# A change to a kernel

A Trainium2 kernel in raw Bass. Each change is traced through the code before it is run; then its result is given, and at the end why.

## The inputs

From the reference program:

~~~python
D_MODEL = 1024
BATCH = 1
SEQ = 1024
DEPTH = 1
DEC_BATCH = 1
DEC_SEQ = 64
PAST_LEN = 256
CHUNK = 64
Q_BLOCK = 128
RET_HEADS = 4
RET_DK = 128
RET_DV = 256
MLA_HEADS = 8
Q_LORA = 512
KV_LORA = 256
NOPE_DIM = 128
ROPE_DIM = 64
V_DIM = 128
D_FF = ((8 * D_MODEL // 3 + 255) // 256) * 256
ROPE_BASE = 10000.0
EPS = 1e-6
RET_QK_W = RET_HEADS * RET_DK
RET_V_W = RET_HEADS * RET_DV
MLA_Q_W = MLA_HEADS * (NOPE_DIM + ROPE_DIM)
MLA_KV_W = MLA_HEADS * (NOPE_DIM + V_DIM)
MLA_V_W = MLA_HEADS * V_DIM
IN_W = 2 * RET_QK_W + 2 * RET_V_W + Q_LORA + KV_LORA + ROPE_DIM + 2 * D_MODEL
kernel_name = "retnet_mla_parallel_gated_stream_step"
_drawn_inputs = setup_inputs
def setup_inputs(seed: int = 0) -> dict:
    key = jax.random.key(seed)
    ks = jax.random.split(key, 24)
    f32 = jnp.float32
    def w(k, shape, fan_in):
        return jax.random.normal(k, shape, f32) * fan_in ** -0.5
    def gain(k, shape):
        return 1.0 + 0.02 * jax.random.normal(k, shape, f32)
    return {
        "x_prompt": jax.random.normal(ks[0], (BATCH, SEQ, D_MODEL), f32),
        "x_sample": jax.random.normal(ks[1], (DEC_BATCH, DEC_SEQ, D_MODEL), f32),
        "cache_ckv": jax.random.normal(ks[2], (DEPTH, DEC_BATCH, PAST_LEN, KV_LORA), f32),
        "cache_kpe": jax.random.normal(ks[3], (DEPTH, DEC_BATCH, PAST_LEN, ROPE_DIM), f32),
        "state_ret": 0.5 * jax.random.normal(ks[4], (DEPTH, DEC_BATCH, RET_HEADS, RET_DK, RET_DV), f32),
        "norm_mix_w": gain(ks[5], (DEPTH, D_MODEL)),
        "w_in": w(ks[6], (DEPTH, D_MODEL, IN_W), D_MODEL),
        "q_norm_w": gain(ks[7], (DEPTH, Q_LORA)),
        "w_uq": w(ks[8], (DEPTH, Q_LORA, MLA_Q_W), Q_LORA),
        "kv_norm_w": gain(ks[9], (DEPTH, KV_LORA)),
        "w_ukv": w(ks[10], (DEPTH, KV_LORA, MLA_KV_W), KV_LORA),
        "ret_gn_w": gain(ks[11], (DEPTH, RET_V_W)),
        "w_ret_o": w(ks[12], (DEPTH, RET_V_W, D_MODEL), RET_V_W),
        "w_mla_o": w(ks[13], (DEPTH, MLA_V_W, D_MODEL), MLA_V_W),
        "w_out": w(ks[14], (DEPTH, D_MODEL, D_MODEL), D_MODEL),
        "norm_ffn_w": gain(ks[15], (DEPTH, D_MODEL)),
        "w_gate_up": w(ks[16], (DEPTH, D_MODEL, 2 * D_FF), D_MODEL),
        "w_down": w(ks[17], (DEPTH, D_FF, D_MODEL), D_FF),
        "norm_final_w": gain(ks[18], (D_MODEL,)),
    }
def setup_inputs(seed=0):
    import zlib
    import numpy as np
    out = dict(_drawn_inputs(seed))
    spreads = {}
    factors = {'q_norm_w': 8.0,
     'kv_norm_w': 2.734,
     'ret_gn_w': 8.0,
     'norm_ffn_w': 4.03,
     'norm_final_w': 8.358,
     'cache_ckv': 2.794,
     'cache_kpe': 3.891}
    for name, (base, spread) in spreads.items():
        noise = np.random.default_rng([zlib.crc32(name.encode()), seed]).standard_normal(out[name].shape)
        drawn = base * np.exp(spread * noise) if base else spread * noise
        out[name] = __import__('jax').numpy.asarray(drawn.astype(out[name].dtype))
    for name, factor in factors.items():
        out[name] = (out[name] * factor).astype(out[name].dtype)
    return out
~~~

## The kernel

This version passes the check below. Parts that the changes do not touch are left out, as marked.

~~~python
from contextlib import ExitStack
import concourse.bass as bass
from concourse import mybir
F32 = mybir.dt.float32
F32R = mybir.dt.float32r
ALU = mybir.AluOpType
ACT = mybir.ActivationFunctionType
AX = mybir.AxisListType
P = 128
D_MODEL = 1024
SEQ = 1024
DEC = 64
# ... lines 13 to 15 left out
RH, DK, DV = 4, 128, 256
# ... lines 17 to 27 left out
HALF = TOK // 2
# ... lines 29 to 33 left out
X_OPENS, Y_OPENS, Z_OPENS = 0, 1, 3
FIRST_ORDER = (0, 3, 2, 1, 4, 5, 6)
OCTETS, STEPS, UNITS = 6, 7, 28
GATE_RET, GATE_A, GATE_B, BRANCH_RET, BRANCH_MLA, MIX_OUT = range(OCTETS)
# ... lines 38 to 43 left out
C21, C11, C22, C12 = range(4)
# ... lines 45 to 127 left out
def build(nc, a, o):
    with ExitStack() as ctx:
# ... lines 130 to 132 left out
        def sem(name):
            return ctx.enter_context(nc.semaphore(name))
# ... lines 135 to 138 left out
        TMP = 24576
# ... lines 140 to 150 left out
        half = at("half", CON + 1600, [1])
# ... lines 152 to 229 left out
        sq = [at(f"sq{i}", TMP + 4 * HALF * i, [HALF]) for i in range(4)]
# ... lines 231 to 352 left out
        so_low = sem("so_low")
# ... lines 354 to 365 left out
        m_sum = sem("m_sum")
        sm_out, SY_OUT, SM_OUT = x_in[0:STEPS], 48 + 64, 48 + 128
# ... lines 368 to 374 stand in the diff
        tw_sum = sem("tw_sum")
        tw_high = sem("tw_high")
# ... lines 377 to 388 left out
        y_out, Y_OUT = sm_out, [SM_OUT if s in (4, 6) else SY_OUT for s in range(STEPS)]
        s_sum_p = sem("s_sum_p")
        s_high = sem("s_high")
        s_low = sem("s_low")
# ... lines 393 to 468 left out
        def y_sum_at(e, name):
            return 4 * e + ("S3", "S1", "S2", "S4").index(name) + 1
# ... lines 471 to 476 left out
        def d_blocks(g, part_of):
            return slice(2 * part_of, min(2 * part_of + 2, DOWN_GROUPS[g]))
        def down_target(s):
            return (C11, C12, C22, C21, C11, C22, C12)[s]
        LAST_STEP = 2 * UNITS - 4
# ... lines 482 to 488 stand in the diff
            return (0, HALF) if c in (C11, C12) else (HALF, TOK)
        def tile_of(c, p):
            return p if c in (C21, C11) else p + 4
        def acc(c, p):
            c0, c1 = tail_of(c)
            return hg[:, tile_of(c, p), c0:c1]
# ... lines 495 to 500 left out
        def bm(c, p):
            return bm_pair(c, p // 2 * 2)[:, p % 2, :]
        def turn_of(o):
            return 0 if o == GATE_RET else 1
        def final_at(o, c, p):
            return 8 * turn_of(o) + (4 if c in (C11, C12) else 0) + p + 1
        def t_sum_at(o, name, p):
            return 16 * o + {"T3": 2 * p, "T2": 2 * p + 1, "T4": 8 + p, "T1": 12 + p}[name] + 1
        PIECE_OCTETS = (GATE_RET, BRANCH_RET, BRANCH_MLA, MIX_OUT)
# ... lines 510 to 515 left out
        def piece_number(o, i):
            return 16 * PIECE_OCTETS.index(o) + i + (EARLY if o in (BRANCH_MLA, MIX_OUT) else 0)
        def early_number(k):
            return 16 * PIECE_OCTETS.index(BRANCH_MLA) + k
# ... lines 520 to 525 left out
        def operand_turn(o, n):
            s, p = divmod(n, 4)
            if o == MIX_OUT and n in (7, 8):
                return STEPS * o + 3, n - 7
            if o == MIX_OUT and s == 2 or p not in (1, 2) or (o, s) == (MIX_OUT, STEPS - 1):
                return None
            return STEPS * o + s + 1, p - 1
        def operand_raw(j, part_of):
            p = 2 * part_of
            if loaded(j):
                return s_raw[j % 3][:, p:p + 2, :]
            s = j % STEPS
            c = (C11, C22, C11, C22, None, C21)[s]
# ... lines 539 to 550 stand in the diff
        def piece_quadrant(o, i):
            return ((C11, C12, C22, C21) if o == MIX_OUT else (C21, C11, C22, C12))[i // 4], i % 4
# ... lines 553 to 566 left out
        def acc_tiles(c, tiles):
            c0, c1 = tail_of(c)
            first = tile_of(c, 0)
            return hg[:, first + tiles.start:first + tiles.stop, c0:c1]
        def quadrant(c):
            c0, c1 = tail_of(c)
            return hg[:, tile_of(c, 0):tile_of(c, 0) + 4, c0:c1]
# ... lines 574 to 580 left out
        def ret_ahead(h):
# ... lines 582 to 584 left out
            ahead = {("Q", 1): n + 2, ("K", 0): n + 3, ("V", 0): n + 4}
# ... lines 586 to 603 left out
        def _(sp):
# ... lines 605 to 684 left out
            def operand_load(j):
                o, s = divmod(j, STEPS)
                source = (s_x, s_x, s_x, s_yg, s_ym, s_m)[o]
                if j > 2:
                    sp.wait_ge(oct_done, 4 * (j - 2))
                if source is s_m:
                    sp.wait_ge(sm_out[s], SM_OUT)
                elif source is s_yg:
                    sp.wait_ge(sm_out[s], SY_OUT)
                sp.dma_start(s_raw[j % 3][:, :, :], source[s]).then_inc(s_in[j % 3], 16)
            def piece_free(m):
                if m >= PIECES:
# ... lines 697 to 707 left out
                    else:
# ... lines 709 to 711 left out
                        elif u < 8:
                            sp.wait_ge(final_p, final_at(BRANCH_MLA, C11, u - 4))
                        elif u < 16:
                            sp.wait_ge(final_v, final_at(BRANCH_MLA, (C22, C12)[u // 4 - 2], u % 4))
                        else:
                            sp.wait_ge(o_copy, 12 * MIX_OUT + u - 15)
            def early_load(k):
                m = early_number(k)
                c, p = (C11, C12, C22)[k // 4], k % 4
# ... lines 721 to 723 left out
            def piece_load(o, i):
# ... lines 725 to 728 left out
                source = {GATE_RET: yr_spill[tile], BRANCH_RET: gate_spill[0, tile], BRANCH_MLA: gate_spill[1, tile],
                          MIX_OUT: a["x"][:, tile, :]}[o]
                piece_free(m)
                sp.dma_start(pieces[m % PIECES][:, :], source[:, c0:c1]).then_inc(piece_in[m % PIECES], 16)
            def first_loads(c):
                if c == 2:
                    sp.wait_ge(w_low, I_OCT)
                    for half in range(2):
                        row_load(0, 0, half)
                elif c == 5:
# ... lines 739 to 750 stand in the diff
                if o < OCTETS:
                    s, p = divmod(n, 4)
                    j = STEPS * o + s + 2
# ... lines 754 to 756 left out
                    if p == 0 and j < STEPS * OCTETS and loaded(j):
                        operand_load(j)
# ... lines 759 to 807 left out
                if late == MIX_OUT and m >= 12:
                    c, p = divmod(m - 12, 4)
                    sp.wait_ge(o_read, reads_until(MIX_OUT, m - 12))
# ... lines 811 to 813 left out
                    sp.dma_start(h_spill[tile_of(c, p), :, c0:c1], acc(c, p)).then_inc(h_out[p], 16)
# ... lines 815 to 825 left out
            def result_store(o, i, target):
                c, p = divmod(i, 4)
                c0, c1 = tail_of(c)
                sp.dma_start(target[tile_of(c, p), :, c0:c1], acc(c, p)).then_inc(c_out[c], 16)
            def operand_stores(o, p, steps):
                for s in steps:
# ... lines 832 to 838 left out
                    else:
                        sp.wait_ge(final_p if c in (C21, C11) else final_v, final_at(o, c, p))
# ... lines 841 to 847 left out
            def prep_load(q):
                if q:
                    sp.wait_ge(prep_out, 16 * STEPS * q)
# ... lines 851 to 872 left out
            for h in range(RH):
                for s in retention_steps(h):
                    if s[0] == "F":
                        items_ahead(*s[1:])
                    if s[0] == "B":
# ... lines 878 to 882 left out
                        if turn < 8 and at_turn == 3:
                            prep_store(turn, (1, 6))
                        if h == RH - 1 and s[1] in (2, 5):
                            first_loads(s[1])
                    if s == ("A", 8):
                        sp.wait_ge(state_f, 9 * h + 8)
                        sp.dma_start(o["state_p"][:, h, :], s_prompt[h % 2][:, :]).then_inc(state_out[h % 2], 16)
                    if s[0] == "Z":
                        n = 9 * h + s[1]
                        c0, c1 = s[1] * P, min(TOK, (s[1] + 1) * P)
                        if s[1] == 8:
                            sp.wait_ge(state_f, 9 * h + 9)
                            sp.dma_start(o["state_s"][:, h, :], s_sample[h % 2][:, :]).then_inc(state_out[h % 2], 16)
                        sp.wait_ge(zt_copy, n + 1)
                        for j in range(2):
                            sp.dma_start(yr_spill[2 * h + j, :, c0:c1],
                                         zt[n % 2][:, j, 0:c1 - c0]).then_inc(zt_out[n % 2], 16)
                        if n == 9 * RH - 3:
                            first_loads(7)
                if h + 2 < RH:
                    sp.wait_ge(state_out[h % 2], 32 * (h // 2 + 1))
                    state_load(h + 2)
            for octet in range(OCTETS):
                for n in range(UNITS):
                    octet_transfers(octet, n)
            octet_transfers(OCTETS, 0)
            sp.wait_ge(s_low, S2_AT)
# ... lines 910 to 915 left out
            def down_operand_load(j):
                g, s = divmod(j, STEPS)
# ... lines 918 to 920 left out
            def residual_load(c):
                c0, c1 = tail_of(c)
                first = tile_of(c, 0)
                sp.dma_start(quadrant(c), h_spill[first:first + 4, :, c0:c1].rearrange("t p c -> p t c")).then_inc(res_in[c], 16)
# ... lines 925 to 1004 left out
        def _(pe):
# ... lines 1006 to 1197 left out
            def octet_unit(o, s, p):
# ... lines 1199 to 1221 left out
                for half in range(2):
                    cols = slice(QUARTER * half, QUARTER * (half + 1))
                    for k in range(4):
                        if p == 0 and half == 0 and k % 2 == 0:
                            pe.wait_ge(so_low, 2 * j + k // 2 + 1)
# ... lines 1227 to 1278 left out
            def square_sums(src, upper):
                first = NORM_COLUMN + 5 * upper
                for a in range(5):
                    L = P if a < 4 else HALF - 4 * P
                    last = nc.tensor.matmul(ps[0:L, 7, first + a:first + a + 1], src[:, a * P:a * P + L], ones[:, 0:1],
                                            start=False, stop=True, skip_group_check=True)
                return last
# ... lines 1286 to 1295 left out
            for o in range(OCTETS):
                for s in range(STEPS):
# ... lines 1298 to 1302 left out
            def seven_products(pair):
                for j in FIRST_ORDER if pair == 0 else range(7):
# ... lines 1305 to 1311 stand in the diff
                        pe.wait_ge(root_done, ROOT_FFN + 2)
                    elif j == X_OPENS:
# ... lines 1314 to 1316 left out
                    elif j == Z_OPENS:
# ... lines 1318 to 1320 left out
                    th, tl, i = stationary[j]
                    out = bank_pair(name, pair)
# ... lines 1323 to 1328 stand in the diff
                                           j not in (X_OPENS, Y_OPENS, Z_OPENS))
                    last.then_inc(q_done, 1)
# ... lines 1331 to 1344 stand in the diff
            for pair in range(UP_PAIRS):
                seven_products(pair)
            def down_part(u, half):
                g, n = divmod(u, UNITS)
                s, p = divmod(n, 4)
                m, j = DOWN_GROUPS[g], STEPS * g + s
                hi, lo = d_weights(dw_hi, u), d_weights(dw_lo, u)
                cols = slice(QUARTER * half, QUARTER * (half + 1))
# ... lines 1353 to 1424 left out
        def _(act):
# ... lines 1426 to 1437 left out
            def x_squares(tiles):
                for t in tiles:
# ... lines 1440 to 1442 left out
                    nc.scalar.activation(dst[:, :], xt[:, t, :], ACT.Square).then_inc(squared, 1)
            def latent(j, groups=range(NG)):
                for g in groups:
# ... lines 1446 to 1453 left out
                    nc.scalar.activation(dst[:, c0:c1], src, ACT.Square).then_inc(c_high, 1)
# ... lines 1455 to 1543 left out
                (projection if what == "M" else ret_projection)(h, kind, g)
            def besides(n):
                if n >= 9 * RH - 5 and n != 9 * RH - 3 and n != 9 * RH - 2:
# ... lines 1547 to 1552 stand in the diff
                s, p = divmod(m, 4)
                if u < 4:
                    act.wait_ge(p_done, p_order["R", RH - 1, "K", NG - 1] + 1)
# ... lines 1556 to 1570 left out
            def operand_octet(j, part_of):
                blocks = slice(2 * part_of, 2 * part_of + 2)
                if loaded(j):
                    act.wait_ge(s_in[j % 3], 16 * loads_until(j))
                else:
                    act.wait_ge(oct_done, 4 * (j - 2))
                    name, p, o = (None, "S2", "S3", None, None, "S1", None)[j % STEPS], 2 * part_of + 1, BRANCH_MLA
                    if name:
                        act.wait_ge(m_sum, m_sum_at(o, name, p))
                    else:
                        c = (C11, C22)[j % STEPS // 3]
                        act.wait_ge(final_p if c == C11 else final_v, final_at(o, c, p))
                nc.scalar.activation(s_hi[j % 3][:, blocks, :], operand_raw(j, part_of), ACT.Copy).then_inc(so_high, 1)
# ... lines 1584 to 1676 left out
            def weights_high(pair, step):
                before = 7 * (pair - 1)
                if step == "A":
# ... lines 1680 to 1684 left out
                    else:
                        act.wait_ge(oct_done, UNITS * MIX_OUT + 20)
# ... lines 1687 to 1711 left out
            def quadrant_copy(o, c, p):
                u = UNITS * o + 4 * (C11, C12, C22).index(c) + p
                act.wait_ge(oct_done, u + 1)
                if u == 0:
                    act.wait_ge(prep_out, 16 * STEPS * 8)
# ... lines 1717 to 1722 left out
                if o == GATE_A:
                    act.wait_ge(final_p if c == C11 else final_v, final_at(GATE_RET, c, p))
# ... lines 1725 to 1728 left out
                nc.scalar.activation(quarters(acc(c, p)), octet_banks(o, p), ACT.Copy).then_inc(o_copy, 1)
            def gate_function(o, i):
                c, p = divmod(i, 4)
                function = ACT.Silu if o == GATE_RET else ACT.Sigmoid
                if c == C21:
                    act.wait_ge(oct_done, UNITS * o + 12 + p + 1)
                    if o == GATE_A:
                        act.wait_ge(final_p, final_at(GATE_RET, C21, p))
                    if o == GATE_B:
                        act.wait_ge(c_out[C21], 64)
                    nc.scalar.activation(quarters(acc(C21, p)), octet_banks(o, p), function).then_inc(c_act, 1)
                else:
                    act.wait_ge(o_read, reads_until(o, i))
                    nc.scalar.activation(acc(c, p), acc(c, p), function).then_inc(c_act, 1)
# ... lines 1743 to 1751 stand in the diff
                for bank, c0, c1 in ((6, 0, 2 * P), (7, 2 * P, HALF)):
                    ins = nc.scalar.activation(res_inv[:, first + c0:first + c1], ps[:, bank, 0:c1 - c0], ACT.Copy)
                ins.then_inc(root_done, 1)
            def residual_gain(i):
# ... lines 1756 to 1758 left out
                act.wait_ge(sq_done, i + 1)
                nc.scalar.activation(acc(c, p), acc(c, p), ACT.Copy, scale=gains[:, G_F + t:G_F + t + 1]).then_inc(h_gain, 1)
            def operand_high(j, src, blocks=slice(0, 4)):
                nc.scalar.activation(sx_hi[j][:, blocks, :], src, ACT.Copy).then_inc(s_high, 1)
            def first_operand_high(p):
                act.wait_ge(h_gain, 4 * C11 + p + 1)
                if p == 0:
                    act.wait_ge(o_copy, 12 * OCTETS)
                operand_high(0, acc(C11, p), p)
            for o in range(OCTETS):
                for n in range(UNITS):
                    g = UNITS * o + n
                    s, p = divmod(n, 4)
# ... lines 1772 to 1778 stand in the diff
                        gate_function(late, m - 12)
                    if late == MIX_OUT and m >= 12:
                        residual_square(m - 12)
                    late, m = divmod(g - 3, UNITS)
                    if late == MIX_OUT and m >= 12:
                        residual_gain(m - 12)
                    if o == MIX_OUT and 21 <= n < 25:
                        first_operand_high(n - 21)
                    if o == MIX_OUT and n == 21:
                        weights_high(0, "A")
                    if o == MIX_OUT and n == 25:
                        act.wait_ge(s_sum_p, S3_SUM_AT)
                        operand_high(4, s3_raw[:, :, :])
                    if s < 3 and o < MIX_OUT:
                        quadrant_copy(o, (C11, C12, C22)[s], p)
            weights_high(0, "B")
# ... lines 1795 to 1801 stand in the diff
            act.wait_ge(oct_done, UNITS * OCTETS)
            act.wait_ge(h_gain, 14)
            operand_high(1, acc_tiles(C12, slice(0, 2)), slice(0, 2))
# ... lines 1805 to 1822 left out
            def down_operand_high(j, part_of):
                blocks = d_blocks(j // STEPS, part_of)
                act.wait_ge(d_in[j % 3], D_IN + 16 * (j // 3 + 1))
                if j < 3 and part_of == 0:
                    act.wait_ge(q_done, 7 * (UP_PAIRS - 1) + (2, 6, 7)[j])
                nc.scalar.activation(d_hi[j % 3][:, blocks, :], d_raw[j % 3][:, blocks, :], ACT.Copy).then_inc(do_high, 1)
            def fin_square(dst, src):
                nc.scalar.activation(dst, src, ACT.Square).then_inc(fin_squared, 1)
# ... lines 1831 to 1848 left out
            def first_part(pair):
# ... lines 1850 to 1852 left out
                else:
                    act.wait_ge(sq_read, 1)
                part(p1, pair, "X")
            first_part(0)
            for pair in range(UP_PAIRS):
# ... lines 1858 to 1871 left out
                if pair == 0:
                    for tiles in (slice(0, 2), slice(2, 4)):
                        act.wait_ge(s_sum_p, S2_SUM_AT + tiles.stop)
# ... lines 1875 to 1950 left out
        def _(dve):
# ... lines 1952 to 1993 left out
            def x_sums(tiles):
                for t in tiles:
# ... lines 1996 to 1998 left out
                    nc.vector.tensor_tensor(x_sum[:, :], x_sum[:, :], square[t % 2][:, :], ALU.add).then_inc(summed, 1)
# ... lines 2000 to 2013 left out
            def latent_sum(total, j):
# ... lines 2015 to 2017 left out
                nc.vector.tensor_tensor(total[:, :], total[:, :], square[SQUARE_OF[j]][:, :], ALU.add).then_inc(summed, 1)
# ... lines 2019 to 2023 left out
            def variance(k, bank, width):
                dve.wait_ge(stat_done, 4 * k + 1)
                nc.vector.scalar_tensor_tensor(v_col[:, :], ps[:, bank, 0:TILES], 1.0 / width, eps_col[:, :],
                                               ALU.mult, ALU.add).then_inc(var_done, 1)
# ... lines 2028 to 2199 left out
            def first_octet_sums(p):
# ... lines 2201 to 2207 left out
                nc.vector.tensor_tensor(b11, t3, b11, ALU.add).then_inc(ot_sum, 1)
            def operand_octet_low(j, part_of):
                blocks = slice(2 * part_of, 2 * part_of + 2)
                dve.wait_ge(so_high, 2 * j + part_of + 1)
                low(s_lo[j % 3][:, blocks, :], operand_raw(j, part_of), s_hi[j % 3][:, blocks, :]).then_inc(so_low, 1)
# ... lines 2213 to 2224 left out
            for h in range(RH):
                gamma = 1.0 - 2.0 ** (-5.0 - h)
                for s in retention_steps(h):
# ... lines 2228 to 2239 left out
                    elif s[0] == "B":
                        state = s_prompt[h % 2] if c < 8 else s_sample[h % 2]
                        dve.wait_ge(u_done, n + 1)
                        nc.vector.scalar_tensor_tensor(state[:, :], state[:, :], gamma ** L, ps[:, 4, 0:DV],
                                                       ALU.mult, ALU.add).then_inc(state_f, 1)
# ... lines 2245 to 2251 left out
                    elif s[0] == "N":
# ... lines 2253 to 2256 left out
                                                rstd[0:L, n % 2, :], ALU.subtract, ALU.mult).then_inc(z_norm, 1)
                        if n == 9 * RH - 1:
# ... lines 2259 to 2264 stand in the diff
            def weights_low(pair, step):
                dve.wait_ge(tw_high, 5 * pair + 1 + ("A", "B", "C", "D3", "D4").index(step))
# ... lines 2267 to 2281 left out
            def result_read(o, c, p):
# ... lines 2283 to 2285 left out
                if c == C21 and o in GATES:
                    return
                dve.wait_ge(oct_done, u + 1)
                if c == C21 and o == MIX_OUT:
                    dve.wait_ge(m_sum, m_sum_at(BRANCH_MLA, "S1", p))
                    wait_piece(dve, o, 12 + p)
                    nc.vector.tensor_tensor(quarters(acc(C21, p)), bank, quarters(piece(o, 12 + p)[:, :]), ALU.add)\
                      .then_inc(o_read, 1)
                elif c == C21:
# ... lines 2295 to 2298 left out
                    if o == BRANCH_MLA:
                        dve.wait_ge(c_out[C21], 128)
# ... lines 2301 to 2307 left out
                else:
                    dve.wait_ge(o_copy, 12 * o + 4 * (C11, C12, C22).index(c) + p + 1)
                    nc.vector.tensor_tensor(quarters(acc(c, p)), bank, quarters(acc(c, p)), ALU.add).then_inc(o_read, 1)
            def result_scaled(c, p):
# ... lines 2312 to 2314 left out
                nc.vector.tensor_tensor(bm(c, p), acc(c, p), piece(BRANCH_RET, i)[:, :], ALU.mult).then_inc(m_gated, 1)
            def copy_scaled(k):
# ... lines 2317 to 2322 left out
                nc.vector.tensor_tensor(acc(c, p), acc(c, p), bm(c, p), ALU.add).then_inc(m_gated, 1)
            def features_final(o, c, p):
                i = 4 * c + p
                done = final_p if c in (C21, C11) else final_v
                if o == GATE_RET:
                    dve.wait_ge(c_act, i + 1)
                    wait_piece(dve, o, i)
                    nc.vector.tensor_tensor(bm(c, p), acc(c, p), piece(o, i)[:, :], ALU.mult).then_inc(done, 1)
                else:
                    dve.wait_ge(o_read, reads_until(o, i))
                    if c != C21:
                        dve.wait_ge(m_gated, 12 + 2 * (4 * (C11, C12, C22).index(c) + p) + 2)
                    term = bm(c, p) if c == C21 else piece(o, i)[:, :]
                    nc.vector.tensor_tensor(acc(c, p), acc(c, p), term, ALU.add).then_inc(done, 1)
            def residual_added(s, p):
# ... lines 2338 to 2342 left out
                if c == C22:
                    dve.wait_ge(so_low, 2 * (STEPS * o + 3) + p // 2 + 1)
                dve.wait_ge(m_sum, m_sum_at(BRANCH_MLA, "S4" if c == C12 else "S2", p))
                nc.vector.tensor_tensor(quarters(acc(c, p)), octet_banks(o, p),
                                        quarters(piece(o, 4 * s + p)[:, :]), ALU.add).then_inc(o_copy, 1)
            def first_sum(k):
                name, p = sum_of(k)
                if name == "S3":
                    dve.wait_ge(final_p, final_at(GATE_RET, C11, p))
# ... lines 2352 to 2364 left out
            def features_sums(o, name, p):
                if name == "S3":
                    dve.wait_ge(final_p, final_at(o, C11, p))
                    nc.vector.tensor_tensor(bm(C11, p), acc(C11, p), acc(C21, p), ALU.subtract).then_inc(m_sum, 1)
                elif name == "S1":
                    dve.wait_ge(final_v, final_at(o, C22, p))
                    nc.vector.tensor_tensor(bm(C21, p), acc(C21, p), acc(C22, p), ALU.add).then_inc(m_sum, 1)
                elif name == "S2":
                    dve.wait_ge(m_sum, m_sum_at(o, "S1", p))
                    nc.vector.tensor_tensor(bm(C22, p), bm(C21, p), acc(C11, p), ALU.subtract).then_inc(m_sum, 1)
                else:
                    dve.wait_ge(final_v, final_at(o, C12, p))
                    dve.wait_ge(m_sum, m_sum_at(o, "S2", p))
                    nc.vector.tensor_tensor(bm(C12, p), acc(C12, p), bm(C22, p), ALU.subtract).then_inc(m_sum, 1)
            def up_sums(name, p):
                if name == "S3":
                    dve.wait_ge(h_gain, 4 * C11 + p + 1)
                    if p == 0:
                        dve.wait_ge(ot_low, UNITS * MIX_OUT + 16)
                        dve.wait_ge(sm_out[6], SM_OUT)
                        dve.wait_ge(so_low, 2 * (STEPS * MIX_OUT + 2))
                    nc.vector.tensor_tensor(s3_raw[:, p, :], acc(C11, p), acc(C21, p), ALU.subtract).then_inc(s_sum_p, 1)
                elif name == "S1":
                    dve.wait_ge(h_gain, 4 * C22 + p + 1)
                    dve.wait_ge(s_sum_p, p + 1)
                    nc.vector.tensor_tensor(acc(C21, p), acc(C21, p), acc(C22, p), ALU.add).then_inc(s_sum_p, 1)
                elif name == "S2":
                    dve.wait_ge(s_sum_p, S3_SUM_AT + 2 * p + 1)
                    dve.wait_ge(s_low, p + 1)
                    nc.vector.tensor_tensor(acc(C11, p), acc(C21, p), acc(C11, p), ALU.subtract).then_inc(s_sum_p, 1)
                else:
                    dve.wait_ge(s_sum_p, S2_SUM_AT)
                    dve.wait_ge(s_low, (A12_AT - 2, A12_AT - 2, A12_AT - 1, A12_AT)[p])
                    nc.vector.tensor_tensor(acc(C12, p), acc(C12, p), acc(C11, p), ALU.subtract).then_inc(s_sum_p, 1)
            def operand_low(j, count, src, blocks=slice(0, 4)):
                dve.wait_ge(s_high, count)
                low(sx_lo[j][:, blocks, :], src, sx_hi[j][:, blocks, :]).then_inc(s_low, 1)
            def octet_sums_ahead(o, name, p):
# ... lines 2403 to 2408 left out
                else:
                    dve.wait_ge(ot_low, UNITS * o + p + 1)
                    dve.wait_ge(ot_sum, t_sum_at(o, "T3", p))
                    nc.vector.tensor_tensor(b11, t3, b11, ALU.add).then_inc(ot_sum, 1)
# ... lines 2413 to 2423 left out
            for o in range(OCTETS):
                for n in range(UNITS):
# ... lines 2426 to 2435 left out
                        weights_octet_low(g + 3)
                    late, m = divmod(g - 1, UNITS)
# ... lines 2438 to 2444 stand in the diff
                    if late == BRANCH_MLA and m >= 12:
                        features_final(late, (m - 12) // 4, m % 4)
# ... lines 2447 to 2449 left out
                    if o == MIX_OUT and n == 7:
                        dve.wait_ge(oct_done, UNITS * o + 8)
                        nc.vector.memset(ps[:, 7, NORM_COLUMN:NORM_COLUMN + 10], 0.0).then_inc(set_up, 1)
                    if o == MIX_OUT and 21 <= n < 25:
                        operand_low(0, n - 20, acc(C11, n - 21), n - 21)
                    if o == MIX_OUT and n == 22:
                        weights_low(0, "A")
                    if o == MIX_OUT and n == 26:
                        operand_low(4, S3_AT, s3_raw[:, :, :])
# ... lines 2459 to 2461 left out
                    elif o == MIX_OUT and s < 3:
# ... lines 2463 to 2474 left out
                    if o == MIX_OUT and 20 <= n < 24:
                        up_sums("S3", n - 20)
                    if o == MIX_OUT and n >= 24:
# ... lines 2478 to 2484 stand in the diff
            operand_low(1, A12_AT - 1, acc(C12, 2), 2)
            operand_low(1, A12_AT, acc(C12, 3), 3)
# ... lines 2487 to 2489 left out
            def gated_sum(e, name):
                dst, left, right, op = {"S3": (y_s3, y_a11[:, :], y_a21[:, :], ALU.subtract),
                                        "S1": (y_s1, y_a21[:, :], y_a22[:, :], ALU.add),
# ... lines 2493 to 2501 left out
                elif name == "S3":
                    dve.wait_ge(s_low, S4_AT)
# ... lines 2504 to 2528 left out
            def down_sums(g, name, p):
# ... lines 2530 to 2534 left out
                elif name == "T2":
                    dve.wait_ge(dw_low, UNITS * g + p + 1)
                    dve.wait_ge(dw_sum, dw_sum_at(g, "T3", p))
                    nc.vector.tensor_tensor(b11, b12, b11, ALU.add).then_inc(dw_sum, 1)
# ... lines 2539 to 2547 left out
            def down_operand_low(j, part_of):
                blocks = d_blocks(j // STEPS, part_of)
                dve.wait_ge(do_high, 3 * j + part_of + 1)
# ... lines 2551 to 2554 left out
            for pair in range(UP_PAIRS):
                n = pair + 1
                more = n < UP_PAIRS
                if pair == 0:
                    dve.wait_ge(sq_read, 2)
                    nc.vector.tensor_scalar(norm_var, ps[:, 7, NORM_COLUMN:NORM_COLUMN + 10], 1.0 / D_MODEL, EPS,
                                            ALU.mult, ALU.add).then_inc(var_done, 1)
# ... lines 2562 to 2578 left out
                nc.vector.tensor_tensor(quarters(c11[:, :]), bank_pair("Y", pair), quarters(p1[:, :]),
                                        ALU.add).then_inc(y_full, 1)
# ... lines 2581 to 2593 left out
                nc.vector.tensor_tensor(quarters(u2[:, :]), bank_pair("Z", pair), quarters(u2[:, :]),
                                        ALU.add).then_inc(z_full, 1)
# ... lines 2596 to 2623 left out
            def accumulate(u):
# ... lines 2625 to 2631 left out
                nc.vector.tensor_tensor(quarters(acc(c, p)), quarters(acc(c, p)), ps[:, 2 * p:2 * p + 2, 0:QUARTER],
                                        ALU.add).then_inc(d_free, 1)
            def accumulate_part(half, p):
# ... lines 2635 to 2637 left out
                nc.vector.tensor_tensor(hg[:, t, c0:c0 + QUARTER], hg[:, t, c0:c0 + QUARTER], ps[:, 2 * p + half, 0:QUARTER],
                                        ALU.add).then_inc(d_free, 1)
# ... lines 2640 to 2710 left out
        def _(pool):
            def add_products(r, dst, rows, width, freed, count):
# ... lines 2713 to 2715 left out
                nc.gpsimd.tensor_tensor(dst, rot_cos[0:rows, 0:width], rot_sin[0:rows, 0:width],
                                        ALU.add).then_inc(rot_sum, 1)
# ... lines 2718 to 2720 left out
            def shared_key(g):
                c0, c1 = GROUPS[g]
                pool.wait_ge(g_free, 3 * KPE_AT + g + 1)
                nc.gpsimd.tensor_tensor(kpe_out[0:ROPE, c0:c1], rot_cos[0:ROPE, 0:c1 - c0],
                                        rot_sin[0:ROPE, 0:c1 - c0], ALU.add).then_inc(kpe_added, 1)
# ... lines 2726 to 2736 left out
            def fill(what, h, kind, g):
                key = (what, h, kind, g)
                if key in rot_index:
                    c0, c1 = GROUPS[g]
                    total = {"R": rot_total, "Q": rq[h % 2], "K": rk[h % 2]}[kind]
# ... lines 2742 to 2757 left out
            def prep_sums(q, second):
# ... lines 2759 to 2761 left out
                if not second:
# ... lines 2763 to 2766 left out
                    if q:
                        pool.wait_ge(prep_out, 16 * STEPS * q)
                    nc.gpsimd.tensor_tensor(s1, a21, a22, ALU.add).then_inc(prep_done, 1)
# ... lines 2770 to 2775 left out
            def octet_sums(o, name, p):
# ... lines 2777 to 2786 left out
                elif name == "T2":
                    pool.wait_ge(ot_low, UNITS * o + p + 1)
                    pool.wait_ge(ot_sum, t_sum_at(o, "T3", p))
                    nc.gpsimd.tensor_tensor(b11, t3, b11, ALU.add).then_inc(ot_sum, 1)
            all_free(pool, ATT_END)
            for h in range(RH):
# ... lines 2793 to 2795 left out
                for s in retention_steps(h):
                    if s[0] == "F":
                        fill(*s[1:])
                    elif s[0] == "B":
# ... lines 2800 to 2802 left out
                        nc.gpsimd.tensor_scalar(veps[0:L, n % 2, :], mv[0:L, n % 2, 1:2], EPS, None, ALU.add)\
# ... lines 2804 to 2806 left out
                                                ALU.pow).then_inc(z_rstd, 1)
                        if n % 4 in (1, 2) and n < 32:
# ... lines 2809 to 2818 stand in the diff
                    pool.wait_ge(pair_in[pair % 2], 32 * (pair // 2 + 1))
                    if pair:
# ... lines 2821 to 2830 left out
            for o in range(OCTETS):
                for n in range(UNITS):
                    g = UNITS * o + n
# ... lines 2834 to 2844 stand in the diff
            nc.gpsimd.tensor_tensor(norm_inv, norm_var, norm_half, ALU.pow).then_inc(col_done, 1)
            for pair in range(UP_PAIRS):
# ... lines 2847 to 2850 left out
                nc.gpsimd.tensor_tensor(u3[:, :], u3[:, :], p5[:, :], ALU.add).then_inc(c22_done, 1)
# ... lines 2852 to 2857 left out
            def squares_total(total, k, c0, c1):
# ... lines 2859 to 2862 left out
                nc.gpsimd.tensor_tensor(total[:, c0:c1], total[:, c0:c1], fin_buffer(k)[:, 0:c1 - c0], ALU.add)\
# ... lines 2864 to 2906 left out
        for half in (halves if n[0] % 2 == 0 else halves[::-1]):
# ... lines 2908 to 2917 left out
    for first, tiles in FFN_GROUPS:
# ... lines 2919 to 2972 left out
~~~

## The check

Each version is built for the chip and then run in the instruction-level simulator with its race detector on. The run must end, and the outputs must be finite and agree with the reference within bounds. A version can fail by a data race, a semaphore race, a deadlock, NaN or inf, wrong values, a read of memory that it has not written, or a refusal by the build. The simulator fills memory that was never written with NaN and refuses most reads of bytes that still belong to an earlier tile.

## Change 1, to the kernel above

~~~diff
--- before.py
+++ after.py
@@ -368,7 +368,7 @@
         h_out, H_OUT = c_out, 128
         sq_done = sem("sq_done")
         sq_read = sem("sq_read")
-        sq_sum = sem("sq_sum")
+        sq_sum = [sem(f"sq_sum{i}") for i in range(2)]
         out_done = sem("out_done")
         h_gain = sem("h_gain")
         pair_in = [sem("pair_in0"), sem("pair_in1")]
@@ -482,7 +482,7 @@
         FIN_FIRST = UNITS + 4 * 3
         def fin_buffer(k):
             return fin_sq[k % 4]
-        A11_AT, S3_AT, S1_AT, S2_AT, A12_AT, S4_AT, A22_AT = 4, 5, 6, 7, 10, 12, 13
+        A11_AT, S3_AT, S1_AT, S2_AT, A12_AT, S4_AT, A22_AT = 4, 5, 7, 8, 11, 13, 14
         OPERAND_AT = (A11_AT, A12_AT, S2_AT, S1_AT, S3_AT, S4_AT, A22_AT)
         S3_SUM_AT, S2_SUM_AT, S4_SUM_AT = 4, 12, 16
         def tail_of(c):
@@ -539,12 +539,12 @@
             return acc_tiles(c, slice(p, p + 2)) if s in (0, 3) else bm_pair(c, p)
         def m_sum_at(o, name, p):
             return 16 * turn_of(o) + {"S3": p, "S1": 4 + 2 * p, "S2": 5 + 2 * p, "S4": 12 + p}[name] + 1
-        def square_total(i):
-            return sq[i // 4 % 2]
-        def square_buffer(i):
-            return square_total(i) if i in (0, 4) else sq[2 + (i - 1 - (i > 4)) % 2]
-        def sq_sum_at(i):
-            return i - (i > 4)
+        SQ_PLACE = {0: sq[0], 4: sq[1], 1: sq[2], 2: sq[3], 3: bm(C11, 0), 5: bm(C11, 1), 6: bm(C11, 3), 7: bm(C11, 2),
+                    8: sq[2], 9: sq[3], 10: bm(C11, 0), 11: bm(C11, 3), 12: bm(C11, 1), 13: bm(C11, 2),
+                    14: sq[2], 15: sq[3]}
+        SQ_BEFORE = {8: 1, 9: 2, 10: 3, 11: 6, 12: 5, 13: 7, 14: 8, 15: 9}
+        def sq_added(i):
+            return 16 * (1, 2, 3, 1, 2, 3, 4, 5, 6, 4, 5)[(1, 2, 3, 5, 6, 7, 8, 9, 10, 12, 13).index(i)]
         FIRST_SUMS = UNITS * GATE_A + 6
         def sum_of(k):
             return ("S3", k) if k < 4 else ("S4", k - 12) if k >= 12 else ("S2" if k % 2 else "S1", k // 2 - 2)
@@ -739,12 +739,12 @@
                     sp.wait_ge(prep_out, 16 * STEPS * 8)
                     sp.wait_ge(z_done, 9 * (RH - 1))
                     operand_load(0)
+                    operand_load(1)
                 else:
                     sp.wait_ge(p_done, p_order["R", RH - 1, "V", 8] + 1)
                     for half in range(2):
                         for r in (3, 1):
                             row_load(0, r, half)
-                    operand_load(1)
                     for half in range(2):
                         row_load(0, 2, half)
             def octet_transfers(o, n):
@@ -1305,7 +1305,7 @@
                     name = "XYXZXZX"[j]
                     pe.wait_ge(tw_low, 5 * pair + (1, 1, 2, 3, 4, 3, 5)[j])
                     if pair == 0:
-                        pe.wait_ge(s_low, OPERAND_AT[j])
+                        pe.wait_ge(s_low, OPERAND_AT[j] - (1 if j == Z_OPENS else 0))
                     if pair == 0 and j in (X_OPENS, Y_OPENS, Z_OPENS):
                         pe.wait_ge(o_read, reads_until(MIX_OUT, 4 * C12 + {X_OPENS: 0, Y_OPENS: 1, Z_OPENS: 2}[j]))
                     elif j == X_OPENS and pair == 1:
@@ -1323,6 +1323,8 @@
                     for half in range(2):
                         cols = slice(QUARTER * half, QUARTER * (half + 1))
                         for k in range(4):
+                            if pair == 0 and j == Z_OPENS and half == 0 and k == 2:
+                                pe.wait_ge(s_low, OPERAND_AT[j])
                             wh, wl = (th[:, k, :], tl[:, k, :]) if i is None else (th[:, i, k, :], tl[:, i, k, :])
                             last = product(out[:, half, :], wh, wl, sx_hi[j][:, k, cols], sx_lo[j][:, k, cols],
                                            k == 0 and j in (X_OPENS, Y_OPENS, Z_OPENS), k == 3,
@@ -1331,14 +1333,16 @@
                     if pair == 0 and j == 0:
                         pe.wait_ge(o_read, reads_until(MIX_OUT, 15))
                         pe.wait_ge(set_up, 5)
-                        pe.wait_ge(sq_sum, sq_sum_at(11))
-                        square_sums(square_total(11), 1).then_inc(sq_read, 1)
+                        pe.wait_ge(sq_done, 12)
+                        square_sums(SQ_PLACE[11], 1).then_inc(sq_read, 1)
                     if pair == 0 and j == 3:
-                        pe.wait_ge(sq_sum, sq_sum_at(13))
-                        square_sums(square_total(13), 0)
+                        pe.wait_ge(sq_sum[0], sq_added(10))
+                        square_sums(sq[0], 1)
+                        pe.wait_ge(sq_sum[1], sq_added(13))
+                        square_sums(sq[1], 0)
                         for i in (14, 15):
                             pe.wait_ge(sq_done, i + 1)
-                            last = square_sums(square_buffer(i), 0)
+                            last = square_sums(SQ_PLACE[i], 0)
                         last.then_inc(sq_read, 1)
                     if pair == 0 and j in (4, 5):
                         norm_rows(j - 4)
@@ -1547,6 +1551,8 @@
                     weights_octet({9 * RH - 5: 0, 9 * RH - 4: 1, 9 * RH - 1: 2}[n])
                 if n == 9 * RH - 1:
                     weights_octet(3)
+                    for part_of in range(2):
+                        operand_octet(1, part_of)
                     weights_octet(4)
             def weights_octet(u):
                 o, m = divmod(u, UNITS)
@@ -1743,9 +1749,12 @@
             def residual_square(i):
                 c, p = divmod(i, 4)
                 act.wait_ge(o_read, reads_until(MIX_OUT, i))
-                if i >= 3 and i != 4:
-                    act.wait_ge(sq_sum, sq_sum_at(i - 3 if i in (5, 6) else i - 2))
-                nc.scalar.activation(square_buffer(i)[:, :], acc(c, p), ACT.Square).then_inc(sq_done, 1)
+                if i in SQ_BEFORE:
+                    k = SQ_BEFORE[i]
+                    act.wait_ge(sq_sum[k // 4 % 2], sq_added(k))
+                if i == 3:
+                    act.wait_ge(so_low, 2 * (STEPS * MIX_OUT + 2) + 2)
+                nc.scalar.activation(SQ_PLACE[i][:, :], acc(c, p), ACT.Square).then_inc(sq_done, 1)
             def norm_row_copy(upper):
                 act.wait_ge(stat_done, STAT_FFN + 1 + upper)
                 first = HALF * upper
@@ -1772,7 +1781,7 @@
                     if 4 < g + 3 < UNITS * OCTETS:
                         weights_octet(g + 3)
                     ahead = operand_turn(o, n)
-                    if ahead:
+                    if ahead and ahead[0] > 1:
                         operand_octet(*ahead)
                     late, m = divmod(g - 2, UNITS)
                     if late in (GATE_RET, GATE_A, GATE_B) and m >= 12:
@@ -1795,7 +1804,10 @@
             weights_high(0, "C")
             act.wait_ge(s_sum_p, S2_SUM_AT)
             act.wait_ge(ot_low, UNITS * OCTETS)
-            operand_high(3, quadrant(C21))
+            for total in range(2):
+                act.wait_ge(sq_sum[total], sq_added((10, 12)[total]))
+            for tiles in (slice(0, 2), slice(2, 4)):
+                operand_high(3, acc_tiles(C21, tiles), tiles)
             residual_square(14)
             residual_gain(13)
             operand_high(2, quadrant(C11))
@@ -2259,6 +2271,7 @@
                             weights_octet_low(3)
                             for p in range(2):
                                 first_octet_sums(p)
+                                operand_octet_low(1, p)
                         if n == 9 * RH - 3:
                             for part_of in range(2):
                                 operand_octet_low(0, part_of)
@@ -2438,7 +2451,7 @@
                     if late == BRANCH_RET and m >= 16:
                         result_scaled((m - 12) // 4, m % 4)
                     ahead = operand_turn(o, n)
-                    if ahead:
+                    if ahead and ahead[0] > 1:
                         operand_octet_low(*ahead)
                     if late == BRANCH_MLA and m < 12:
                         copy_scaled(m)
@@ -2478,7 +2491,8 @@
                         up_sums("S1", n - 24)
                         up_sums("S2", n - 24)
             weights_low(0, "C")
-            operand_low(3, S1_AT, quadrant(C21))
+            operand_low(3, S1_AT - 1, acc_tiles(C21, slice(0, 2)), slice(0, 2))
+            operand_low(3, S1_AT, acc_tiles(C21, slice(2, 4)), slice(2, 4))
             operand_low(2, S2_AT, quadrant(C11))
             nc.vector.memset(norm_half, -0.5).then_inc(set_up, 1)
             operand_low(1, A12_AT - 2, acc_tiles(C12, slice(0, 2)), slice(0, 2))
@@ -2809,10 +2823,10 @@
                             prep_sums(n // 4, n % 4 == 2)
             def squares_added(i):
                 pool.wait_ge(sq_done, i + 1)
-                if sq_sum_at(i) > 1:
-                    pool.wait_ge(sq_sum, sq_sum_at(i) - 1)
-                total = square_total(i)
-                nc.gpsimd.tensor_tensor(total[:, :], total[:, :], square_buffer(i)[:, :], ALU.add).then_inc(sq_sum, 1)
+                total = i // 4 % 2
+                if sq_added(i) > 16:
+                    pool.wait_ge(sq_sum[total], sq_added(i) - 16)
+                nc.gpsimd.dma_start(sq[total][:, :], SQ_PLACE[i][:, :], accum_op=ALU.add).then_inc(sq_sum[total], 16)
             def weight_sums(pair, step):
                 b11, b21, b12, b22 = (raw_row(pair, i) for i in range(4))
                 if step == 0:
@@ -2834,11 +2848,11 @@
                     if n < 2 and o == 0:
                         octet_sums(0, "T3", n + 2)
                         octet_sums(0, "T2", n + 2)
-                    if o == MIX_OUT and n >= 15 and n - 14 not in (4, 14):
+                    if o == MIX_OUT and n >= 15 and n - 14 not in (4, 11):
                         squares_added(n - 14)
                     if o == MIX_OUT and n == 17:
                         weight_sums(0, 0)
-                    if o == MIX_OUT and n == 23:
+                    if o == MIX_OUT and n == 21:
                         weight_sums(0, 1)
             pool.wait_ge(var_done, 4)
             pool.wait_ge(set_up, 6)
~~~

### Trace

1. Hunks in order.
   - `sq_sum` becomes two semaphores.
   - The operand counters shift by one from S1 on.
   - `square_total`, `square_buffer` and `sq_sum_at` give way to `SQ_PLACE`, `SQ_BEFORE` and `sq_added`; four `bm(C11, p)` tiles become square buffers.
   - `operand_load(1)` moves from c == 7 to c == 5.
   - PE waits for one count less at j = 3, then for the full count at k = 2.
   - After j = 0, PE column-sums only square 11. After j = 3 it sums `sq[0]`, `sq[1]`, 14 and 15.
   - ACT and DVE convert octet operand 1 before the octet loop, and the in-loop turns for it are skipped.
   - `residual_square` gets new waits.
   - ACT waits on both totals and splits operand 3; DVE splits its low part.
   - Pool replaces the adds by accumulating DMAs, now also skips 11, and runs `weight_sums(0, 1)` at n = 21.

2. Operand counters. DVE gives operand 0 counts 1 to 4, operand 4 count 5, operand 3 counts 6 and 7, operand 2 count 8, and operand 1 counts 9, 10 and 11. The constants are S1_AT 7, S2_AT 8 and A12_AT 11, then 13 and 14. `S4_AT` was 12 after 10, so the gap is kept. ACT increments `s_high` in the same order, with two calls for operand 3. PE at j = 3 waits for 6 and reads k = 0, 1, then waits for 7 at k = 2 of half 0, and half 1 comes later. The counters agree.

3. Accumulation counts. Total 0 gets i = 1, 2, 3, 8, 9, 10 with 16, 32, 48, 64, 80, 96. Total 1 gets 5, 6, 7, 12, 13 with 16 to 80. Pool first waits for `sq_added(i) - 16`, so one accumulate is in flight per semaphore and a partial increment cannot stand in for a completed DMA. The Trainium skill's page on DMA says an accumulate reads its destination and writes it later, so the earlier DMA's semaphore must be awaited; that wait is present. Accumulation is legal on the GpSimd queue, and no cast is visible. Seeds: square 0 in `sq[0]` is covered by `sq_done` 2 before i = 1; square 4 in `sq[1]` by `sq_done` 6 before i = 5.

4. Buffer reuse. Square 8 takes `sq[2]` after 1 (`sq_sum[0]` ≥ 16), 9 takes `sq[3]` after 2 (32), 10 takes `bm(C11, 0)` after 3 (48). Square 11 takes `bm(C11, 3)` after 6 (`sq_sum[1]` ≥ 32), 12 takes tile 1 after 5 (16), 13 takes tile 2 after 7 (48). Squares 14 and 15 follow 8 (64) and 9 (80). Each pair matches `SQ_PLACE`.

5. First use of `bm(C11)` for squares. Its earlier reader is MIX_OUT operand 2, j = 37. At i = 3 ACT waits for `so_low` ≥ 2 * 37 + 2 = 76, the count of its second part. The high part is earlier on ACT and is implied by the low. This closes that hazard.

6. Is every square summed once? Upper columns: `sq[0]` holds 0 to 3 and 8 to 10, and 11 goes separately. Lower: `sq[1]` holds 4 to 7, 12 and 13, with 14 and 15 separate. All sixteen are covered. The matmuls use start=False onto the memset columns, and `set_up` is awaited first.

7. Octet operand 1. SP issues `operand_load(0)` then `operand_load(1)`, on separate semaphores. ACT waits on `s_in`, then high, and DVE low waits for `so_high` 3 and 4. DVE gives operand 0 its low parts at n = 33 and operand 1 at n = 35, so `so_low` keeps its order. The address overlap of `s_raw[1]` and `s_hi[1]` with retention buffers is in left-out lines.

8. Operand 3 on ACT now waits for `sq_sum[0]` ≥ 96 and `sq_sum[1]` ≥ 64. These free `bm(C11, 0)` and `bm(C11, 1)`, which suggests an overlay of that pair. Whether anything overlays tiles 2 and 3 is in left-out lines. Pool can issue 10 and 12 within its loop: their squares precede these waits on ACT, so no cycle appears.

9. Who else relied on `sq_read`? Formerly PE did `square_sums(square_total(11), 1).then_inc(sq_read, 1)`; `square_total(11)` is `sq[11 // 4 % 2]` = `sq[0]`. So `sq_read` ≥ 1 meant that PE had finished reading `sq[0]`. Now the same increment follows only the read of `SQ_PLACE[11]`, which is `bm(C11, 3)`. The read of `sq[0]` comes after product j = 3 and, of the `sq_read` counts, is covered only by 2.

10. The unchanged consumer is ACT's `first_part`: in its last branch `act.wait_ge(sq_read, 1)`, then `part(p1, pair, "X")`. What can this wait protect? PSUM is a poor candidate: the three `o_read` waits give X, Y and Z the octet banks of p = 0, 1, 2, so X is banks 0 and 1, while the sums go to bank 7. That leaves the destination `p1`. In the passing code the only square tile whose last PE read ended at `sq_read` 1 was `sq[0]`; `sq[1]`, `sq[2]` and `sq[3]` were still read before count 2. `p1` has HALF columns, the size of one `sq` tile. Its address line is left out, but the wait points to `p1` lying on `sq[0]`.

11. Does another order close it? PE order is product 0, sum of 11 (`sq_read` = 1), product 3, then the `sq[0]` read. Product 0 alone completes the X value that `p1` takes, so ACT can write once that and `sq_read` 1 are met, while PE runs product 3. ACT's `sq_sum[0]` ≥ 96 orders Pool's DMAs before ACT, not PE's read. None of the other printed ACT waits before `first_part(0)` follows PE's `sq[0]` read. The Trainium skill's overview says engines run in parallel and unsynchronised access to the same memory is a hazard.

12. Weighing. Counters, reuse and accumulate ordering close. The exposed spot is `sq[0]`, read by PE after the release that used to cover it, against ACT's write of `p1`. The overlap itself is inferred from the surviving wait, so some chance of passing remains, as does a smaller doubt about the earlier `operand_load(1)` and `bm(C11, 2)` and `bm(C11, 3)`. The forecast is a data race reported by the detector.

Verdict before the run: it fails with a data race (chance of passing: 36 in 100).

### Result

The version failed with a data race.

~~~text
RaceCondition: Single-core race (core 0)
WRITE(s_raw1_152) without proper synchronization with prior op READ(xn_lo_75) which is PE instruction #4183, but this WRITE is only synchronized with PE instructions through #4169. The current op is SDMA packets on HWDGE queue of SP (qSPDynamicHW) engines 0,1,2,3,4,5,6,7,8,9,10,11,12,13,14,15 (#274 on engine 0).
Prior Instruction I-6914 :  PE Matmult out=[dt.float32@ps_set+3584:[[4096, 128], [1, 256]]] in=[dt.float32r@wv_hi_125_set+512:[[2048, 128], [1024, 2], [1, 128]], dt.float32r@xn_lo_75_set+5120:[[8704, 128], [1, 128]]] start_tensor_calc=False stop_tensor_calc=False tile_size=(128, 128) tile_position=(0, 0) 
Current Instruction I-724 :  SP DMACopy out=[dt.float32@s_raw1_152_set:[[2176, 128], [1, 2176]]] in=[dt.float32@s_x_set+278528:[[2176, 128], [1, 2176]]] queue=qSPDynamicHW mode=Copy oob_is_err=True cce_op=AluOpType.bypass single_packet=False ant_dge_precooked=True  update:S[s_in1]+=16
~~~

## Trying a fix

The current operation is SP's load into `s_raw1` from `s_x` at 278528 = 128 * 2176, plane 1: `operand_load(1)`. The prior one is PE #4183, reading `xn_lo` at 5120 = 4 * 1088 + 768 with `wv_hi`: a V projection of chunk 6. SP is ordered only after PE #4169. Moving the call into `c == 5` put it ahead of `p_order["R", RH - 1, "V", 8] + 1`; `oct_done` is not awaited for j = 1, and `z_done` covers earlier heads. The load needs that V wait. A wait at c == 5 could stall SP before transfers that V likely needs, so the old place after it is used. A similar slip: `sq_read` 1 no longer follows PE's read of `sq[0]`, on which `p1` likely lies (step 9); that read must return before the increment.

~~~diff
--- before.py
+++ after.py
@@ -740,5 +740,4 @@
                     sp.wait_ge(z_done, 9 * (RH - 1))
                     operand_load(0)
-                    operand_load(1)
                 else:
                     sp.wait_ge(p_done, p_order["R", RH - 1, "V", 8] + 1)
@@ -746,4 +745,5 @@
                         for r in (3, 1):
                             row_load(0, r, half)
+                    operand_load(1)
                     for half in range(2):
                         row_load(0, 2, half)
@@ -1335,8 +1335,8 @@
                         pe.wait_ge(set_up, 5)
                         pe.wait_ge(sq_done, 12)
-                        square_sums(SQ_PLACE[11], 1).then_inc(sq_read, 1)
+                        square_sums(SQ_PLACE[11], 1)
+                        pe.wait_ge(sq_sum[0], sq_added(10))
+                        square_sums(sq[0], 1).then_inc(sq_read, 1)
                     if pair == 0 and j == 3:
-                        pe.wait_ge(sq_sum[0], sq_added(10))
-                        square_sums(sq[0], 1)
                         pe.wait_ge(sq_sum[1], sq_added(13))
                         square_sums(sq[1], 0)
~~~

The load again follows the completed V projections, and SP issues it at Z step 33, before ACT waits for it at n = 35, so no cycle appears. All counts stay. PE's `sq[0]` sum waits for 96, which needs nothing from PE after product 0, and `sq_read` 1 covers `sq[0]` again. The main risk is the conversion moved ahead of the octets: `s_hi[1]` or `s_lo[1]` may lie on retention buffers still in use. Passing is somewhat more likely than not. Chance of passing: 62 in 100.

The patched version passed the check.

The run confirms the cause for `s_raw1_152`, though the patched version was not run on a chip. The patch cures that fault and gives up the earlier issue of `operand_load(1)`.

The `sq[0]` hunks rest on a guess at left-out lines, were not tested alone and take back part of the deferral. "that read must return before the increment" is too strong: ACT could wait for `sq_read` 2 instead, if left-out lines allow it.

## Why change 1 failed

The rule that decides it is in the message: a write must be ordered after an earlier read of the same bytes. Before the change `sp.wait_ge(p_done, p_order["R", RH - 1, "V", 8] + 1)` gave that order.

A chip is exposed too, because the Trainium skill's overview calls unsynchronised access to the same memory by parallel engines a real hazard; no chip run is shown here.

The trace in hindsight. The outcome was right by a wrong cause. Steps 9 to 11 decided it on `sq[0]` and `p1`; the detector reported another pair of buffers.

Step 7 touched the real place but named the other owner only as "retention buffers". It listed the new load order and never asked which wait the load left behind: `p_done` was dropped. Step 12 ranked this as "a smaller doubt".

Step 10 rested on a left-out address and inferred it from the surviving wait. The runs neither confirm nor refute that second race: the patched version restores the `sq[0]` read before `sq_read` 1 together with the load's place, and no run separates the two. Step 8's overlay doubt about tiles 2 and 3 of `bm(C11, p)` also rested on left-out lines; the patched version keeps that use and passes the check.

To carry over. When a DMA load moves to an earlier branch, list the waits that stood before it in the old branch and ask which readers of the destination bytes, under any name, each one covered. An overlap left unprinted should be ranked by the wait that was lost.
